# A change to a kernel

A Trainium2 kernel in raw Bass. Each change is traced through the code before it is run; then its result is given, and at the end why.

## The inputs

From the reference program:

~~~python
D_MODEL = 1024
BATCH = 1
SEQ = 2048
DEPTH = 1
GRID_W = 64
FNET_GROUPS = 4
FNET_GROUP_DIM = 128
FNET_WIDTH = FNET_GROUPS * FNET_GROUP_DIM
NA_HEADS = 8
NA_HEAD_DIM = 64
NA_WIDTH = NA_HEADS * NA_HEAD_DIM
NA_ROW_WIN = 8
NA_COL_WIN = 16
RPB_ROWS = 2 * NA_ROW_WIN - 1
RPB_COLS = 2 * NA_COL_WIN - 1
N_BRANCHES = 2
IN_WIDTH = FNET_WIDTH + 3 * NA_WIDTH + N_BRANCHES * D_MODEL
D_FF = 2816
CONV_W = 3
RMS_EPS = 1e-6
kernel_name = "fnet_natten_gated_hybrid_encoder"
_drawn_inputs = setup_inputs
def setup_inputs(seed: int = 0) -> dict:
    key = jax.random.key(seed)
    ks = jax.random.split(key, 16)
    f32 = jnp.float32
    L, D = DEPTH, D_MODEL
    nrm = lambda k, shape, scale: jax.random.normal(k, shape, f32) * scale
    return {
        "x": jax.random.normal(ks[0], (BATCH, SEQ, D), f32),
        "norm1_g": 1.0 + nrm(ks[1], (L, D), 0.05),
        "w_in": nrm(ks[2], (L, D, IN_WIDTH), D ** -0.5),
        "b_gate": nrm(ks[3], (L, N_BRANCHES, D), 0.1),
        "rpb": nrm(ks[4], (L, NA_HEADS, RPB_ROWS, RPB_COLS), 0.5),
        "w_fa": nrm(ks[5], (L, FNET_WIDTH, D), FNET_WIDTH ** -0.5),
        "w_nb": nrm(ks[6], (L, NA_WIDTH, D), NA_WIDTH ** -0.5),
        "w_out": nrm(ks[7], (L, D, D), D ** -0.5),
        "norm2_g": 1.0 + nrm(ks[8], (L, D), 0.05),
        "w_up": nrm(ks[9], (L, D, 2 * D_FF), D ** -0.5),
        "conv_w": nrm(ks[10], (L, CONV_W, 2 * D_FF), CONV_W ** -0.5),
        "conv_b": nrm(ks[11], (L, 2 * D_FF), 0.02),
        "w_down": nrm(ks[12], (L, D_FF, D), D_FF ** -0.5),
        "final_g": 1.0 + nrm(ks[13], (D,), 0.05),
    }
def setup_inputs(seed=0):
    import zlib
    import numpy as np
    out = dict(_drawn_inputs(seed))
    spreads = {}
    factors = {'b_gate': 3.641, 'conv_b': 4.155}
    for name, (base, spread) in spreads.items():
        noise = np.random.default_rng([zlib.crc32(name.encode()), seed]).standard_normal(out[name].shape)
        drawn = base * np.exp(spread * noise) if base else spread * noise
        out[name] = __import__('jax').numpy.asarray(drawn.astype(out[name].dtype))
    for name, factor in factors.items():
        out[name] = (out[name] * factor).astype(out[name].dtype)
    return out
~~~

## The kernel

This version passes the check below. Parts that the changes do not touch are left out, as marked.

~~~python
from contextlib import ExitStack
import numpy as np
import concourse.bass as bass
from concourse import mybir
F32 = mybir.dt.float32
F32R = mybir.dt.float32r
BF16 = mybir.dt.bfloat16
ALU = mybir.AluOpType
ACT = mybir.ActivationFunctionType
AX = mybir.AxisListType
P = 128
D = 1024
SEQ = 2048
KD = D // P
NTOK = SEQ // P
BLK = 512
# ... lines 17 to 20 left out
FNET_W = FNET_GROUPS * FNET_DIM
HEADS, HEAD_DIM = 8, 64
NA_W = HEADS * HEAD_DIM
# ... lines 24 to 26 left out
BANKS = 8
QR, QC = 8, 16
def f32(ap):
    return ap.bitcast(F32)
SPLIT = ((0, 0), (0, 1), (1, 0))
def at_least(engine, sem, value):
    if value > 0:
        engine.wait_ge(sem, value)
class Pool:
    def __init__(self, nc, ctx, tag):
        self.nc, self.ctx, self.tag = nc, ctx, tag
    def sb(self, name, shape, dt=F32):
        return self.ctx.enter_context(self.nc.sbuf_tensor(f"{self.tag}_{name}", shape, dt))
    def banks(self):
        return self.ctx.enter_context(self.nc.psum_tensor(f"{self.tag}_psum", [P, BANKS, BLK], F32))
    def sem(self, name):
        return self.ctx.enter_context(self.nc.semaphore(f"{self.tag}_{name}"))
    def sems(self, name, n):
        return [self.sem(f"{name}{i}") for i in range(n)]
# ... lines 46 to 54 left out
KR, KC = 16, 32
TI, TJ = ROWS // QR, GRID_W // QC
# ... lines 57 to 70 left out
AT_STORES = HEADS // 2 - 1 + TI
# ... lines 72 to 78 left out
def input_phase(nc, const_in, step, steps, low, raw, x, w_in, norm_g, b_gate, eye, rpb, mask, u_out, qT_out, v_out, kT_out, gT_out, gate_w,
                padded, shifted, tables, stored, padded_in):
    RAW, STAGES, XS = 2, 4, 2
    with ExitStack() as ctx:
# ... lines 83 to 86 left out
        wraw = raw[:, 0:RAW * D].rearrange("p (i k q) -> p i k q", i=RAW, k=KD)
        stage = raw[:, RAW * D:RAW * D + STAGES * BLK].rearrange("p (i t) -> p i t", i=STAGES)
        xt = m.sb("xt", [P, XS, D])
# ... lines 90 to 100 left out
        x_in = m.sems("x_in", XS)
# ... lines 102 to 108 left out
        w_in_raw = m.sems("w_in_raw", RAW)
        w_head = m.sem("w_head")
        w_tail = m.sem("w_tail")
        mm_done = m.sem("mm_done")
        evac_done = m.sem("evac_done")
        gate_stored = m.sem("gate_stored")
# ... lines 115 to 138 left out
        def _(sp):
            def load_w(t):
                if t >= RAW:
                    sp.wait_ge(w_tail, t - RAW + 1)
                sp.dma_start(wraw[:, t % RAW], w_in[src_tile[t]]).then_inc(w_in_raw[t % RAW], 16)
# ... lines 144 to 188 left out
            def load_gate(t):
                sp.wait_ge(w_tail, UQVK + t - RAW + 1)
                sp.dma_start(wraw[:, t % RAW], w_in[UQVK + t]).then_inc(w_in_raw[t % RAW], 16)
            def store_gate_w(t):
                sp.wait_ge(w_tail, UQVK + t + 1)
                at_least(sp, gate_stored, 16 * t)
                sp.dma_start(gate_w[t], f32(w[:, :, slot[UQVK + t] - KEPT])).then_inc(gate_stored, 16)
# ... lines 196 to 199 left out
            def table(n):
                j, r, to, at, rows = TABLES[n]
                src = shifted[j].rearrange("h q r c -> h q (r c)")[:, :, at * KC:(at + rows) * KC]
                dst = tables[j, :, r].rearrange("h q r c -> h q (r c)")[:, :, to * KC:(to + rows) * KC]
                sp.dma_start(dst, src).then_inc(padded_in, 16)
# ... lines 205 to 243 left out
            sp.wait_ge(gate_stored, 16 * NS)
            assert n == STORES
        @block.gpsimd
        def _(pool):
            for t in range(UQVK + NG):
                pool.wait_ge(w_head, t + 1)
                nc.gpsimd.tensor_tensor(half(1, t), wraw[:, t % RAW], f32(half(0, t)), ALU.subtract).then_inc(w_tail, 1)
        @block.vector
        def _(dve):
# ... lines 253 to 256 left out
            def head(t):
                dve.wait_ge(w_in_raw[t % RAW], 16 * (t // RAW + 1))
                if free_at[t]:
                    dve.wait_ge(mm_done, free_at[t])
                if UQVK + 2 <= t < UQVK + NS:
                    dve.wait_ge(gate_stored, 16 * (t - UQVK - 1))
                nc.vector.tensor_copy(half(0, t), wraw[:, t % RAW]).then_inc(w_head, 1)
            dve.wait_ge(const_in, 48)
# ... lines 265 to 306 left out
        def _(act):
            act.wait_ge(const_in, 48)
            def evac(n, func, **kw):
                act.wait_ge(mm_done, n + 1)
                if n >= STAGES:
                    act.wait_ge(stored[n % STAGES], 16 * (n // STAGES))
                nc.scalar.activation(stage[:, n % STAGES], ps[:, bank(n)], func, **kw).then_inc(evac_done, 1)
            def stats(t):
                act.wait_ge(x_in[t % XS], 16 * (t // XS + 1))
# ... lines 316 to 321 left out
            def h_heads(t):
                act.wait_ge(x_turned, t + 1)
                for g in range(2):
                    nc.scalar.activation(rows(0, slice(4 * g, 4 * g + 4), t),
                                         ps[:, 2 * (t % 2) + g].rearrange("p (k q) -> p k q", q=P),
                                         ACT.Copy).then_inc(head_done, 1)
# ... lines 328 to 339 left out
            for _ in range(16):
                act.wait_ge(mm_done, n + 1)
                act.wait_ge(stored[n % STAGES], 16 * (n // STAGES))
                nc.scalar.activation(stage[:, n % STAGES].rearrange("p (j b c) -> p j b c", b=QR, c=QC),
                                     ps[:, n % BANKS].rearrange("p (b j c) -> p j b c", b=QR, c=QC)[:, :, ::-1],
                                     ACT.Copy, scale=HEAD_DIM ** -0.5).then_inc(evac_done, 1)
# ... lines 346 to 354 left out
        def _(pe):
            pe.wait_ge(const_in, 48)
# ... lines 357 to 383 left out
            for t in range(NTOK):
# ... lines 385 to 387 left out
                if t == 0:
                    pe.wait_ge(w_tail, 4)
                slab(t, t)
            n = NTOK
            def narrow(t, n):
                pe.wait_ge(w_tail, t + 1)
# ... lines 394 to 398 left out
            pe.wait_ge(w_tail, 12)
# ... lines 400 to 405 left out
            for t in range(NG):
                pe.wait_ge(w_tail, UQVK + t + 1)
# ... lines 408 to 410 left out
def fourier_phase(nc, step, steps, low, raw, qk_in, qT, kT, u, pos_table, chan_table, fnT_out, gate_w, b_gate, gT_out,
                  in_stored, padded_in, stored, gate_stored):
    A = SEQ // P
    CW = 128
# ... lines 415 to 425 left out
    with ExitStack() as ctx:
# ... lines 427 to 430 left out
        st = m.sb("st", [P, A, CW])
# ... lines 432 to 436 left out
        Y = m.sb("Y", [P, 2, A, CW], F32R)
# ... lines 438 to 442 left out
        X = m.sb("X", [P, 2, 2 * XB, 2, P], F32R)
# ... lines 444 to 448 left out
        tab_in, u_in = m.sem("tab_in"), m.sems("u_in", URING)
# ... lines 450 to 453 left out
        gw_in, gate_mm, gate_out = m.sems("gw_in", KEPT), m.sem("gate_mm"), m.sem("gate_out")
# ... lines 455 to 461 left out
        def _(sp):
# ... lines 463 to 465 left out
            def load_u(h):
                if h >= URING:
                    sp.wait_ge(stored, 16 * (h - URING + 1))
                sp.dma_start(ub[:, h % URING], u[h]).then_inc(u_in[h % URING], 16)
            def store_group(g):
                sp.wait_ge(mirror_done, 3 * (g + 1))
                sp.dma_start(fnT_out[g * P:(g + 1) * P, :], flat(g)).then_inc(stored, 16)
# ... lines 473 to 492 left out
            for half in range(2):
                for dst, src in ((qraw, qT), (kraw, kT)):
                    sp.dma_start(dst[half * HEAD_DIM:(half + 1) * HEAD_DIM].rearrange("p r c -> p (r c)"),
                                 src[0:HEAD_DIM, :]).then_inc(qk_in, 16)
# ... lines 497 to 512 left out
        def _(dve):
            V = nc.vector
# ... lines 515 to 524 left out
            def dft16(h):
# ... lines 526 to 550 left out
                V.engine_nop().then_inc(y_ready, 1)
# ... lines 552 to 569 left out
                V.engine_nop().then_inc(y_ready, 1)
# ... lines 571 to 597 left out
        def _(act):
            def tables():
                act.wait_ge(tab_in, 32)
                nc.scalar.activation(ctab[:, 0], craw[:, :], ACT.Copy).then_inc(tab_head, 1)
                nc.scalar.activation(tab[:, 0], traw[:, :], ACT.Copy).then_inc(tab_head, 1)
            def heads(h):
                for e in range(2):
# ... lines 605 to 607 left out
                    nc.scalar.activation(Y[:, 0, e::2], ub[:, h % URING, e::2], ACT.Copy).then_inc(y_head, 1)
            def spectrum(g):
                for j in range(XB):
# ... lines 611 to 614 left out
                    nc.scalar.activation(X[:, 0, 2 * j:2 * j + 2].rearrange("p d r c -> p (d r c)")[:, 0:w],
                                         ps[:, (USES * g + j) % FB, 0:w], ACT.Copy).then_inc(x_head, 1)
            def reals(g):
                for q, (d, w) in enumerate(DS):
# ... lines 619 to 622 left out
                    nc.scalar.activation(real[:, n % 2, 0:w * P], ps[:, (USES * g + XB + 2 * q) % FB, 0:w * P],
                                         ACT.Copy, scale=ORTHO).then_inc(real_done, 1)
            def gates(*units):
                for v in units:
# ... lines 627 to 632 left out
                    act.dma_start(gT_out[t * P:(t + 1) * P, SEQ - BLK:SEQ], sig[:, v % 2]).then_inc(gate_stored, 16)
# ... lines 634 to 660 left out
        def _(pe):
# ... lines 662 to 669 left out
            def gates(*units):
                for v in units:
                    at_least(pe, gw_in[v % KEPT], 16 * (v // KEPT))
                    at_least(pe, gate_out, v - 1)
# ... lines 674 to 719 left out
def fourier_tables():
    A, N = SEQ // P, SEQ
# ... lines 722 to 725 left out
        pos[:, d] = np.concatenate([np.cos(th), -np.sin(th)], 1)
        if 0 < d < 8:
            sign = 1.0 if d == 6 else -1.0
            pos[:, 8 + d] = sign * np.concatenate([np.sin(th), np.cos(th)], 1)
    th = 2 * np.pi * ((b * c) % FNET_DIM) / FNET_DIM
    chan = np.stack([np.cos(th), np.sin(th)], 1)
# ... lines 732 to 739 stand in the diff
    N = HEADS * TILES
    PARTS = 4
    SB, PTB, OB, TB = (0, 1, 2), (3, 4), (5, 6), 7
    with ExitStack() as ctx:
        m = Pool(nc, ctx, "at")
        qraw, kraw = raw_queries(raw)
        size = 2 * SEQ
# ... lines 747 to 760 left out
        v_in, bias_in = m.sems("v_in", 2), [m.sems(f"bias_in{i}_", KINDS) for i in range(2)]
        k_in = m.sem("k_in")
        qk_heads, q_tail, k_tail = (m.sem(x) for x in ("qk_heads", "q_tail", "k_tail"))
# ... lines 764 to 766 left out
        def whole(h):
            return h + 2
# ... lines 769 to 771 left out
        def turn_at(n):
# ... lines 773 to 775 left out
            if pair == HEADS // 2 - 1 and t in (21, 25, 29):
                return pair, (t - 21) // 4
            return None
        block = ctx.enter_context(nc.Block())
        @block.sync
        def _(sp):
            sp.dma_start(ident[:, :], eye).then_inc(const_in, 16)
# ... lines 783 to 790 left out
            def load_raw(h, dst, src, tail, landed):
                sp.wait_ge(tail, whole(h - 1))
                for half in range(2):
                    sp.dma_start(dst[half * HEAD_DIM:(half + 1) * HEAD_DIM].rearrange("p r c -> p (r c)"),
                                 src[h * HEAD_DIM:(h + 1) * HEAD_DIM, :]).then_inc(landed, 16)
            def load(h):
                if h:
                    load_raw(h, qraw, qT, q_tail, qk_in)
                    load_raw(h, kraw, kT, k_tail, k_in)
# ... lines 800 to 805 left out
                load_values(h)
            def store(pair):
                sp.wait_ge(evac, 4 * (pair + 1))
                sp.dma_start(atT_out[pair * P:(pair + 1) * P, :], atT[:, :]).then_inc(stored, 16)
            for h in range(HEADS):
# ... lines 811 to 816 stand in the diff
                sp.wait_ge(evac, 4 * pair + i + 1)
                tokens = slice(i * QR * GRID_W, (i + 1) * QR * GRID_W)
                sp.dma_start(atT_out[pair * P:(pair + 1) * P, tokens],
                             atT[:, i * QR:(i + 1) * QR].rearrange("p r c -> p (r c)")).then_inc(stored, 16)
        @block.gpsimd
        def _(pool):
            G = nc.gpsimd
            up = slice(HEAD_DIM, P)
            for rows, heads in ((slice(0, QR), 3), (slice(QR, ROWS), 2 * PARTS)):
                pool.wait_ge(qk_heads, heads)
                if heads > 3:
                    pool.wait_ge(q_tail, 1)
                G.tensor_tensor(qs[up, 0, rows], qraw[up, rows], f32(qs[up, 0, rows]), ALU.subtract).then_inc(q_tail, 1)
            pool.wait_ge(q_tail, whole(0))
            for h in range(1, HEADS):
                s = h % 2
                pool.wait_ge(qk_heads, 2 * PARTS * h + PARTS)
                if h > 1:
                    pool.wait_ge(k_tail, whole(h - 1))
                G.tensor_tensor(qs[up, s], qraw[up], f32(qs[up, s]), ALU.subtract).then_inc(q_tail, 1)
                pool.wait_ge(qk_heads, 2 * PARTS * (h + 1))
                pool.wait_ge(q_tail, whole(h))
                G.tensor_tensor(kl[:, s], kraw[:, :], f32(kh[:, s]), ALU.subtract).then_inc(k_tail, 1)
        @block.vector
        def _(dve):
            V = nc.vector
# ... lines 843 to 849 left out
            def reduce(n):
# ... lines 851 to 856 left out
                V.tensor_tensor_reduce(out=halves[0], in0=halves[1],
                                       in1=bias_rows(bias[:, h % 2, KIND[j]], KIND[i]), scale=-1.0, scalar=3.0e38,
                                       op0=ALU.add, op1=ALU.min, accum_out=negmax[:, n:n + 1]).then_inc(s_red, 1)
            def copy(n):
# ... lines 861 to 863 left out
                V.tensor_copy(pT[:, n % 3], ps[:, PTB[n % 2]].rearrange("p (k q) -> p k q", k=KT)).then_inc(pT_copied, 1)
            def invert(n):
                dve.wait_ge(p_exp, n + 1)
                V.reciprocal(inverse[:, n:n + 1], total[:, n:n + 1]).then_inc(inverted, 1)
            def first_k_tail(rows, heads):
                dve.wait_ge(qk_heads, heads)
                V.tensor_tensor(kl[:, 0, rows], kraw[:, rows], f32(kh[:, 0, rows]), ALU.subtract).then_inc(k_tail, 1)
# ... lines 871 to 879 left out
        def _(act):
            def qk_head(h, part):
# ... lines 882 to 892 left out
                src = (qraw, kraw)[part // PARTS]
                nc.scalar.activation(dst[:, s, r], src[:, r], ACT.Copy).then_inc(qk_heads, 1)
# ... lines 895 to 900 left out
            def divide(n):
                h, t, _, _ = where(n)
                if n == 0:
                    act.wait_ge(fn_stored, 16 * FNET_GROUPS)
                    act.wait_ge(gate_stored, 16 * 2 * KD)
# ... lines 906 to 913 left out
            def turn(pair, i):
                act.wait_ge(turned, 4 * pair + i + 1)
                if pair and i == 0:
                    act.wait_ge(stored, 16 * pair)
                nc.scalar.activation(
                    atT[:, i * QR:(i + 1) * QR].rearrange("p b (j c) -> p j b c", c=QC),
                    ps[:, TB].rearrange("p (j b c) -> p j b c", b=QR, c=QC)[:, :, ::-1], ACT.Copy).then_inc(evac, 1)
            for part in (PARTS, PARTS + 1, 0, PARTS + 2, PARTS + 3, 1, 2, 3):
                qk_head(0, part)
            for n in range(-4, N + 1):
# ... lines 924 to 928 left out
                if 0 <= n < N:
# ... lines 930 to 932 left out
                    if h + 1 < HEADS and late <= t < late + 2 * PARTS:
                        qk_head(h + 1, t - late)
            turn(HEADS // 2 - 1, TI - 1)
        @block.tensor
        def _(pe):
            def scores(n):
                h, t, i, j = where(n)
                if n == 0:
                    pe.wait_ge(q_tail, 1)
                    pe.wait_ge(k_tail, 1)
                elif t == 0 or n == TJ:
                    pe.wait_ge(q_tail, whole(h))
                    pe.wait_ge(k_tail, whole(h))
# ... lines 946 to 980 left out
            pe.wait_ge(const_in, 48 + 16)
# ... lines 982 to 985 left out
                    transpose(n + 2)
                if n >= 0:
                    values(n)
                    if turn_at(n - 1):
                        turn(*turn_at(n - 1))
# ... lines 991 to 1007 stand in the diff
        wo = m.sb("wo", [P, 2, KD, KD, P], F32R)
        xt = m.sb("xt", [P, 3, D])
        h2 = m.sb("h2", [P, 2, D])
        turned_sb = m.sb("turned", [P, 1, KD, P])
        square = m.sb("square", [P, D], BF16)
        ident = m.sb("ident", [P, P])
        gain = m.sb("gain", [P, KD])
# ... lines 1015 to 1022 stand in the diff
        out_mm, x2_done, sumsq_done, mean_done, root_done, h2_done = (
            m.sem(s) for s in ("out_mm", "x2_done", "sumsq_done", "mean_done", "root_done", "h2_done"))
        turned, evac = m.sem("turned_mm"), m.sem("evac")
        order, mix_at, out_at = [("mix", 0)], [0], []
        for b in range(NBLK):
            for s in range(KD):
                if s < KD - 1 or b < NBLK - 1:
                    mix_at.append(len(order))
                    order.append(("mix", (s + 1) % KD))
                if b == 0:
                    out_at.append(len(order))
                    order.append(("out", s))
        FIRST = mix_at[KD] + KD % 2 + 1
        def raw_w(n):
# ... lines 1037 to 1042 stand in the diff
            return sum(w_slot(q) == w_slot(n) for q in range(n + 1))
        def loads(b, s):
            return (s < KD - 1 or b < NBLK - 1) + (b == 0)
        block = ctx.enter_context(nc.Block())
        @block.sync
# ... lines 1048 to 1054 stand in the diff
                at_least(sp, w_tail, n - 3 if n < FIRST else n - 1)
                kind, t = order[n]
# ... lines 1057 to 1068 stand in the diff
                sp.wait_ge(mix_tail, NBLK * KD)
                sp.wait_ge(hT_stored, 16 * (NTOK // 2))
# ... lines 1071 to 1082 stand in the diff
                    n = b * KD + s
                    at_least(sp, mix_done, n - 1)
                    for branch in range(2):
                        r = branch * D + s * P
                        sp.dma_start(gate[:, n % 2, branch], gT[r:r + P, b * BLK:(b + 1) * BLK]
                                     ).then_inc(g_in[n % 2], 16)
                    for _ in range(loads(b, s)):
                        if count[0] < len(order):
                            load_w()
                for t in range(TPB):
                    n = b * TPB + t
# ... lines 1094 to 1099 stand in the diff
                        load_a(b + 1, 2 * t + 1)
                    elif t == 1:
# ... lines 1102 to 1108 stand in the diff
                    count[0] += 1
                    kind, t = order[n]
                    pool.wait_ge(w_head, n + 1)
                    dst = w[:, :, t % 2] if kind == "mix" else wo[:, :, :, t]
                    nc.gpsimd.tensor_tensor(dst[:, 1], raw_w(n), f32(dst[:, 0]), ALU.subtract).then_inc(w_tail, 1)
# ... lines 1114 to 1124 stand in the diff
                if b < NBLK - 1:
                    for k in range(KA):
                        a_tails(b + 1, k)
        @block.vector
        def _(dve):
            V = nc.vector
            count = [0]
# ... lines 1132 to 1135 left out
            def w_heads(b, s, number):
                for _ in range(number):
                    n = count[0]
                    count[0] += 1
                    kind, t = order[n]
                    dve.wait_ge(w_in_raw[w_slot(n)], 16 * w_turn(n))
                    if kind == "mix":
                        at_least(dve, branch_mm, 2 * (b * KD + s))
                        dst = w[:, 0, t % 2]
                    else:
                        if t == 0:
                            dve.wait_ge(at_stored, 16 * AT_STORES)
                        dst = wo[:, 0, :, t]
                    V.tensor_copy(dst, raw_w(n)).then_inc(w_head, 1)
            def a_heads(b, k):
# ... lines 1151 to 1157 stand in the diff
                at_least(dve, mix_done, n)
                for branch in range(2):
                    dve.wait_ge(branch_mm, 2 * n + branch + 1)
                    V.tensor_tensor(prod[:, branch], ps[:, 2 * (n % 2) + branch], gate[:, n % 2, branch],
                                    ALU.mult).then_inc(multiplied, 1)
                dve.wait_ge(multiplied, 2 * n + 2)
                at_least(dve, mix_tail, n - 1)
                V.tensor_tensor(mix[:, n % 2], prod[:, 0], prod[:, 1], ALU.add).then_inc(mix_done, 1)
            def mix_tails(n):
                dve.wait_ge(mix_head, n + 1)
                V.tensor_tensor(mixed[:, 1, n % KD], mix[:, n % 2], f32(mixed[:, 0, n % KD]),
                                ALU.subtract).then_inc(mix_tail, 1)
            def finish(b, t):
                n = b * TPB + t
                c = slice(n, n + 1)
                dve.wait_ge(x_in[n % 3], 16 * (n // 3 + 1))
                for half in range(2):
                    dve.wait_ge(out_mm, 2 * n + half + 1)
                    part = xt[:, n % 3, half * HALF:(half + 1) * HALF]
                    V.tensor_tensor(part, ps[:, 4 + half], part, ALU.add).then_inc(x2_done, 1)
                dve.wait_ge(sumsq_done, n + 1)
                V.tensor_scalar(mean[:, c], sumsq[:, c], 1.0 / D, EPS, ALU.mult, ALU.add).then_inc(mean_done, 1)
                dve.wait_ge(root_done, n + 1)
                after(V.reciprocal(rstd[:, c], root[:, c]))
                after(V.tensor_scalar(corr[:, c], rstd[:, c], rstd[:, c], mean[:, c], ALU.mult, ALU.mult))
                after(V.tensor_scalar(scale[:, c], corr[:, c], -0.5, 1.5, ALU.mult, ALU.add))
                after(V.tensor_tensor(rstd[:, c], rstd[:, c], scale[:, c], ALU.mult))
# ... lines 1185 to 1195 stand in the diff
                mix_tails(b * KD + KD - 1)
                for t in range(TPB):
                    finish(b, t)
                    if b < NBLK - 1:
                        a_heads(b + 1, 2 * t)
# ... lines 1201 to 1207 stand in the diff
                    act.wait_ge(out_mm, 2 * TPB * (n // KD))
                nc.scalar.activation(mixed[:, 0, n % KD], mix[:, n % 2], ACT.Copy).then_inc(mix_head, 1)
            def stats(n):
                act.wait_ge(x2_done, 2 * n + 2)
                at_least(act, sumsq_done, n)
                nc.scalar.activation(square[:, :], xt[:, n % 3], ACT.Square,
                                     accum_out=sumsq[:, n:n + 1]).then_inc(sumsq_done, 1)
                act.dma_start(x2_out[n * P:(n + 1) * P, :], xt[:, n % 3]).then_inc(x2_stored[n % 3], 16)
                act.wait_ge(mean_done, n + 1)
                nc.scalar.activation(root[:, n:n + 1], mean[:, n:n + 1], ACT.Sqrt).then_inc(root_done, 1)
            def spill(n):
                act.wait_ge(turned, n + 1)
                if n:
                    act.wait_ge(hT_stored, 16 * n)
                for k in range(KD):
                    nc.scalar.activation(turned_sb[:, 0, k], ps[:, 6 + k // 4, (k % 4) * P:(k % 4 + 1) * P], ACT.Copy,
                                         scale=gain[:, k:k + 1]).then_inc(evac, 1)
# ... lines 1225 to 1230 stand in the diff
                    if b and s == 1:
                        spill(b * TPB - 1)
                for t in range(TPB):
                    stats(b * TPB + t)
                    if t:
                        spill(b * TPB + t - 1)
            spill(NTOK - 1)
        @block.tensor
        def _(pe):
            def branches(b, s):
                n = b * KD + s
                pe.wait_ge(w_tail, mix_at[n] + 1)
                for branch in range(2):
                    at_least(pe, multiplied, 2 * (n - 2) + branch + 1)
                    ks = range(branch * KA // 2, (branch + 1) * KA // 2)
                    for k in ks:
                        if s == 0:
                            pe.wait_ge(a_tail, b * KA + k + 1)
                        for a, c in SPLIT:
                            last = nc.tensor.matmul(ps[:, 2 * (n % 2) + branch], w[:, a, s % 2, k], act_s[:, c, k],
# ... lines 1251 to 1253 left out
            def output(b, t):
                n = b * TPB + t
                for half in range(2):
                    at_least(pe, x2_done, 2 * (n - 1) + half + 1)
                    if n == 0:
                        pe.wait_ge(w_tail, out_at[(half + 1) * SPH - 1] + 1)
# ... lines 1260 to 1268 left out
            def turn(n):
                pe.wait_ge(h2_done, n + 1)
                at_least(pe, evac, KD * n)
# ... lines 1272 to 1275 left out
            pe.wait_ge(const_in, 64 + 32)
# ... lines 1277 to 1286 left out
def conv_ffn_phase(nc, const_in, step, steps, x2, hT, w_up, w_down, conv, final_g, hid_d, split_d, out,
                   front, x2_stored, hT_stored, raw_in):
    FK = D_FF // P
    UP = 2 * FK
    PAIRS = FK // 2
    PASSES = 2
    HT = SEQ // PASSES
    KH = KD // 2
    PASS = FK * PASSES
    PER = 7
    UPI = PER * PASS
    MADE = PER * FK
    RING = 4
    HALF = D // 2
    TH = NTOK // 2
    SA, RA, RB = 6, 4, 4
    LAST = PASS - 1
    VAL, GATE = 0, 1
    PREP = 28
    with ExitStack() as ctx:
        m = Pool(nc, ctx, "ff")
        w = m.sb("w", [P, RING, 2, BLK], F32R)
# ... lines 1309 to 1317 stand in the diff
            u = Pool(nc, up, "ff")
            fs = u.sb("fs", [P, KH, BLK])
            with ExitStack() as first:
                wraw = Pool(nc, first, "ff").sb("wraw", [P, 2, PER, BLK])
            again = u.sb("again", [P, PER, 2, BLK], F32R)
# ... lines 1323 to 1336 left out
        w_raw, summed, w_head, w_tail, used = (
            m.sems("w_raw", 2), m.sem("summed"), m.sem("w_head"), m.sem("w_tail"), m.sem("used"))
        split_stored, again_in = m.sems("split_stored", RING), m.sems("again_in", PER)
# ... lines 1340 to 1342 left out
        hid_stored, fix_stored = m.sems("hid_stored", 2), m.sem("fix_stored")
        a_head, a_tail, step_used, bank_done, evicted = (
            m.sem(s) for s in ("a_head", "a_tail", "step_used", "bank_done", "evicted"))
        y_in = m.sem("y_in")
        sumsq_done, mean_done, root_done, y_done, stored = (
            m.sem(s) for s in ("sumsq_done", "mean_done", "root_done", "y_done", "stored"))
# ... lines 1349 to 1358 left out
        X, Y, V, Z, P2, P4, P3 = range(7)
# ... lines 1360 to 1369 left out
        def raws(p, k):
            if p == 0 and k >= 2:
                return early[:, 4 * (k - 2):4 * (k - 2) + 4]
            return st[:, 4 * (k % 2):4 * (k % 2) + 4]
        def raw_d(p, k):
            return st[:, k] if p else early_d[:, k]
        def source(p, i):
# ... lines 1377 to 1384 left out
            return st[:, 4 + k] if p else raws(0, k)[:, 2]
# ... lines 1386 to 1405 left out
        a_in, a_base = raw_in, (48 * PASSES,) * RA
# ... lines 1407 to 1413 left out
        def wait_a(engine, q):
            engine.wait_ge(a_in[q % RA], loaded(q, 0, a_base))
# ... lines 1416 to 1440 left out
        def _(sp):
            def load_pair(n):
                j = n % FK
                if n >= 2:
                    sp.wait_ge(w_tail, PER * (n - 1))
                for kh in range(2):
                    src = w_up[2 * j:2 * j + 2, :, kh * BLK:(kh + 1) * BLK].rearrange("r p c -> p r c")
                    sp.dma_start(wraw[:, n % 2, 4 * kh:4 * kh + 2], src).then_inc(w_raw[n % 2], 16)
            def load_a(p, k):
# ... lines 1450 to 1454 left out
                for s, (kh, blk) in enumerate(((0, 0), (0, 1), (1, 1))):
                    r, t = (KH * kh + k) * P, p * HT + blk * BLK
                    sp.dma_start(dst[:, s], hT[r:r + P, t:t + BLK]).then_inc(raw_in[k], 16)
# ... lines 1458 to 1464 left out
            def store_split(i):
                sp.wait_ge(w_tail, i + 1)
                sp.dma_start(split_d[i], f32(w[:, i % RING])).then_inc(split_stored[i % RING], 16)
            def load_split(i):
# ... lines 1469 to 1471 left out
                else:
                    sp.wait_ge(w_tail, MADE if s >= 3 else MADE - PER)
# ... lines 1474 to 1479 left out
            def load_raw(q):
                p, k = divmod(q, KD2)
                if q >= RA:
                    sp.wait_ge(a_tail, q - RA + 1)
                    sp.wait_ge(w_tail, MADE + q - RB + 1)
# ... lines 1485 to 1493 left out
                for n, (th, kh) in enumerate(pieces(q, 0)):
                    r = (KD2 * kh + k) * P
                    sp.dma_start(a_raw(q)[:, n], hid_d[r:r + P, th * HT:(th + 1) * HT]).then_inc(a_in[q % RA], 16)
                for n, (kh, ch) in enumerate(pieces(q, 1)):
                    r = KD2 * kh + k
                    src = w_down[ch * PAIRS + r // 2][:, r % 2 * HALF:(r % 2 + 1) * HALF]
                    sp.dma_start(b_raw(q)[:, n], src).then_inc(b_in[q % RB], 16)
# ... lines 1501 to 1516 left out
            def store_y(n):
                sp.wait_ge(y_done, n + 1)
                sp.dma_start(out[n * P:(n + 1) * P, :], y[:, n]).then_inc(stored, 16)
# ... lines 1520 to 1522 left out
            sp.dma_start(param[:, 0:UP], conv).then_inc(const_in, 16)
# ... lines 1524 to 1563 left out
            for q in range(2, NQ):
                load_raw(q)
                if q == 4:
                    sp.wait_ge(used, UPI)
                    every = bass.AP(final_g.tensor, final_g.offset, [[0, P], [1, D]])
                    sp.dma_start(gain[:, :], every).then_inc(const_in, 16)
# ... lines 1570 to 1583 left out
            sp.wait_ge(stored, 16 * NTOK)
# ... lines 1585 to 1589 left out
        def split_out(i, part):
            whole = w[:, i % RING, part]
# ... lines 1592 to 1595 left out
        def _(pool):
            def w_tails(i):
                pool.wait_ge(w_head, i + 1)
                nc.gpsimd.tensor_tensor(split_out(i, 1), parts(i), f32(split_out(i, 0)), ALU.subtract).then_inc(w_tail, 1)
# ... lines 1600 to 1605 left out
            pool.wait_ge(w_tail, PER)
# ... lines 1607 to 1612 left out
            for q in range(NQ):
                i = MADE + q
                pool.wait_ge(w_head, i + 1)
                nc.gpsimd.tensor_tensor(w[:, i % RING, 1], b_raw(q)[:, 0], f32(w[:, i % RING, 0]),
                                        ALU.subtract).then_inc(w_tail, 1)
        @block.vector
        def _(dve):
# ... lines 1620 to 1624 left out
            def sums(n):
                raw = wraw[:, n % 2]
# ... lines 1627 to 1633 left out
                T.tensor_tensor(raw[:, 6], raw[:, 4], raw[:, 3], ALU.subtract).then_inc(summed, 1)
            def combine(p, k):
                a, b, d, e = (raws(p, k)[:, s] for s in range(4))
                dve.wait_ge(raw_in[k], 48 * (p + 1))
# ... lines 1638 to 1659 left out
            def u_three(n):
                dve.wait_ge(p_mm, 3 * n + 3)
                dve.wait_ge(u_done, 7 * n + 1)
                T.tensor_tensor(c[:, n % 2, GATE, 0:BLK], c[:, n % 2, VAL, BLK:], bank(n, V), ALU.add).then_inc(u_done, 1)
# ... lines 1664 to 1697 left out
            def first_w_tail(i):
                dve.wait_ge(w_head, i + 1)
                T.tensor_tensor(split_out(i, 1), parts(i), f32(split_out(i, 0)), ALU.subtract).then_inc(w_tail, 1)
            def product(n):
                dve.wait_ge(silu_done, n + 1)
                dve.wait_ge(conv_done, 2 * n + 2)
                T.tensor_tensor(c[:, n % 2, VAL], val, gate, ALU.mult).then_inc(prod_done, 1)
# ... lines 1705 to 1712 left out
            def hid_tail(q):
                dve.wait_ge(a_head, q + 1)
                T.tensor_tensor(hid[:, q % SA, 1], a_raw(q)[:, 0], f32(hid[:, q % SA, 0]),
                                ALU.subtract).then_inc(a_tail, 1)
# ... lines 1717 to 1738 left out
            def normalise(n):
                s = slice(n, n + 1)
                if n == 0:
                    dve.wait_ge(const_in, 96 + 32)
# ... lines 1743 to 1762 left out
            dve.wait_ge(const_in, 96 + 16)
# ... lines 1764 to 1837 left out
        def _(act):
            def w_heads(i):
                act.wait_ge(summed, i // PER + 1)
                at_least(act, used, i - RING + 1)
                if i >= RING:
                    act.wait_ge(split_stored[i % RING], 16 * (i // RING))
                nc.scalar.activation(split_out(i, 0), parts(i), ACT.Copy).then_inc(w_head, 1)
            def hid_head(q):
# ... lines 1846 to 1853 left out
                nc.scalar.activation(hid[:, q % SA, 0], a_raw(q)[:, 0], ACT.Copy).then_inc(a_head, 1)
            def down_head(q):
# ... lines 1856 to 1865 left out
                nc.scalar.activation(w[:, i % RING, 0], b_raw(q)[:, 0], ACT.Copy).then_inc(w_head, 1)
# ... lines 1867 to 1871 left out
            def heads(p, first, last):
                for i in range(first, last):
# ... lines 1874 to 1884 left out
                    nc.scalar.activation(place(i)[:, 0], source(p, i), ACT.Copy).then_inc(c_head, 1)
            def first_product(n):
# ... lines 1887 to 1889 left out
                nc.scalar.activation(c[:, n % 2, VAL, 0:BLK], bank(n, X), ACT.Copy).then_inc(first_in, 1)
# ... lines 1891 to 1896 left out
            def silu(n):
                act.wait_ge(conv_done, 2 * n + 1)
                nc.scalar.activation(gate, gate, ACT.Silu).then_inc(silu_done, 1)
# ... lines 1900 to 1906 left out
            for k in range(KH):
                w_heads(k)
                if k == 2:
                    for s in range(3):
                        act.wait_ge(x2_stored[s], 16 * len(range(s, NTOK, 3)))
                    act.wait_ge(hT_stored, 16 * NTOK)
                heads(0, 4 * k, 4 * k + 4)
            act.wait_ge(const_in, 96 + 16)
# ... lines 1915 to 1957 left out
        def _(pe):
# ... lines 1959 to 1965 left out
            def four(n, k):
# ... lines 1967 to 1970 left out
                else:
                    pe.wait_ge(w_tail, i + 1)
# ... lines 1973 to 1985 left out
            def second(n, s):
# ... lines 1987 to 1990 left out
                else:
                    pe.wait_ge(w_tail, i + 1)
# ... lines 1993 to 2008 left out
            def down(p):
# ... lines 2010 to 2014 left out
                for ks in groups:
                    pe.wait_ge(a_tail, p * KD2 + ks[-1] + 1)
                    pe.wait_ge(w_tail, MADE + p * KD2 + ks[-1] + 1)
# ... lines 2018 to 2038 left out
def encoder_layer(nc, x, w_in, norm1_g, b_gate, rpb, w_mix, w_out, norm2_g, w_up, w_down, conv, final_g,
# ... lines 2040 to 2042 left out
    u, v = scratch("u", FNET_GROUPS, P, NTOK, FNET_DIM), scratch("v", HEADS, 4 * GRID_W, ROWS // 4, HEAD_DIM)
    qT, kT = scratch("qT", NA_W, SEQ), scratch("kT", NA_W, SEQ)
    gT = scratch("gT", 2 * D, SEQ)
    fnT, atT = scratch("fnT", FNET_W, SEQ), scratch("atT", NA_W, SEQ)
    x2, hT = scratch("x2", SEQ, D), scratch("hT", D, SEQ)
    padded = scratch("padded", 2, HEADS, REL_R, REL_C)
    shifted = scratch("shifted", KINDS, HEADS, QC, REL_R, KC)
    tables = scratch("tables", KINDS, HEADS, QR, QC, TAB_R, KC)
    hidden = scratch("hidden", D_FF, SEQ)
    split = scratch("split", 7 * (D_FF // P), P, 2, BLK)
    gate_w = scratch("gate_w", 2 * KD, P, 2, KD, P)
    with ExitStack() as outer:
        const_in = Pool(nc, outer, "in").sem("const_in")
        step, steps = Pool(nc, outer, "in").sem("step"), [0]
        qk_in = Pool(nc, outer, "at").sem("qk_in")
# ... lines 2058 to 2077 stand in the diff
    return w.reshape(KD, P, -1, P).transpose(2, 1, 0, 3)
def kernel(x, norm1_g, w_in, b_gate, rpb, w_fa, w_nb, w_out, norm2_g, w_up, conv_w, conv_b, w_down, final_g):
    import concourse.bacc as _bacc
    from concourse.bass_utils import run_bass_kernel_spmd as _run
    x, norm1_g, w_in, b_gate, rpb, w_fa, w_nb, w_out, norm2_g, w_up, conv_w, conv_b, w_down, final_g = (
        np.asarray(a) for a in (x, norm1_g, w_in, b_gate, rpb, w_fa, w_nb, w_out, norm2_g, w_up, conv_w, conv_b,
# ... lines 2084 to 2086 left out
    layout = {
        "x": x.reshape(SEQ, D),
        "w_in": column_tiles(w_in[0]),
# ... lines 2090 to 2092 left out
        "w_mix": column_tiles(np.concatenate([w_fa[0], w_nb[0]], axis=0)),
# ... lines 2094 to 2109 left out
    args.append(nc.dram_tensor("out_0_dram", (SEQ, D), F32, kind="ExternalOutput").ap())
# ... lines 2111 to 2113 left out
~~~

## The check

Each version is built for the chip and then run in the instruction-level simulator with its race detector on. The run must end, and the outputs must be finite and agree with the reference within bounds. A version can fail by a data race, a semaphore race, a deadlock, NaN or inf, wrong values, a read of memory that it has not written, or a refusal by the build. The simulator fills memory that was never written with NaN and refuses most reads of bytes that still belong to an earlier tile.

## Change 1, to the kernel above

~~~diff
--- before.py
+++ after.py
@@ -732,8 +732,11 @@
     return pos.astype(np.float32), chan.astype(np.float32)
 def window_mask():
     return np.full((P, 2 * HEADS * REL_R * REL_C // P), NEG, np.float32)
+def mixer_raws(raw):
+    return (raw[:, 0:4 * BLK].rearrange("p (i q) -> p i q", i=4),
+            raw[:, 4 * BLK:8 * BLK].rearrange("p (i k q) -> p i k q", i=2, k=KD))
 def attention_phase(nc, const_in, low, raw, qk_in, qT, kT, v, tables, eye, atT_out,
-                    fn_stored, gate_stored, stored):
+                    fn_stored, gate_stored, stored, fnT, w_mix, mo_w_in, mo_a_in):
     KT = KR * KC // P
     VG = ROWS // 4
     TILES = TI * TJ
@@ -811,6 +814,13 @@
                 load(h)
                 if h >= 4 and h % 2 == 0:
                     store((h - 4) // 2)
+            sp.wait_ge(q_tail, whole(HEADS - 1))
+            sp.wait_ge(k_tail, whole(HEADS - 1))
+            araw, wraw = mixer_raws(raw)
+            sp.dma_start(wraw[:, 0], w_mix[0]).then_inc(mo_w_in[0], 16)
+            for k in range(4):
+                sp.dma_start(araw[:, k], fnT[k * P:(k + 1) * P, 0:BLK]).then_inc(mo_a_in[k], 16)
+            sp.dma_start(wraw[:, 1], w_mix[1]).then_inc(mo_w_in[1], 16)
             pair = HEADS // 2 - 1
             store(pair - 1)
             for i in range(TI):
@@ -991,17 +1001,16 @@
             turn(HEADS // 2 - 1, TI - 1)
 def mixer_output_phase(nc, const_in, step, steps, x, fnT, atT, gT, w_mix, w_out, norm_g, eye, x2_out, hT_out,
                        front, x2_stored, hT_stored, raw_in,
-                       at_stored):
+                       at_stored, w_in_raw, a_in):
     KA = (FNET_W + NA_W) // P
     HALF = D // 2
     SPH = HALF // P
     with ExitStack() as ctx:
         m = Pool(nc, ctx, "mo")
-        araw = front[:, 0:4 * BLK].rearrange("p (i q) -> p i q", i=4)
-        wraw = front[:, 4 * BLK:8 * BLK].rearrange("p (i k q) -> p i k q", i=2, k=KD)
-        gate = front[:, 8 * BLK:12 * BLK].rearrange("p (i b q) -> p i b q", i=2, b=2)
-        prod = front[:, 12 * BLK:14 * BLK].rearrange("p (i q) -> p i q", i=2)
-        mix = front[:, 14 * BLK:16 * BLK].rearrange("p (i q) -> p i q", i=2)
+        araw, wraw = mixer_raws(front[0])
+        gate = front[1][:, 0:4 * BLK].rearrange("p (i b q) -> p i b q", i=2, b=2)
+        prod = front[1][:, 4 * BLK:6 * BLK].rearrange("p (i q) -> p i q", i=2)
+        mix = front[1][:, 6 * BLK:8 * BLK].rearrange("p (i q) -> p i q", i=2)
         act_s = m.sb("act", [P, 2, KA, BLK], F32R)
         mixed = m.sb("mixed", [P, 2, KD, BLK], F32R)
         w = m.sb("w", [P, 2, 2, KA, P], F32R)
@@ -1015,8 +1024,7 @@
         sumsq, mean, root, rstd, corr, scale = (
             m.sb(s, [P, NTOK]) for s in ("sumsq", "mean", "root", "rstd", "corr", "scale"))
         ps = m.banks()
-        a_in, w_in_raw, g_in, x_in = (
-            m.sems("a_in", 4), m.sems("w_in", 4), m.sems("g_in", 2), m.sems("x_in", 3))
+        g_in, x_in = m.sems("g_in", 2), m.sems("x_in", 3)
         a_head, a_tail, w_head, w_tail = (m.sem(s) for s in ("a_head", "a_tail", "w_head", "w_tail"))
         branch_mm, multiplied, mix_done, mix_head, mix_tail = (
             m.sem(s) for s in ("branch_mm", "multiplied", "mix_done", "mix_head", "mix_tail"))
@@ -1037,6 +1045,10 @@
             if n < FIRST and n % 4 >= 2:
                 return h2[:, n % 2].rearrange("p (k q) -> p k q", q=P)
             return wraw[:, n % 2]
+        def raw_a(n):
+            if 4 <= n < KA:
+                return xt[:, (n - 4) // 2, n % 2 * BLK:(n % 2 + 1) * BLK]
+            return araw[:, n % 4]
         def w_slot(n):
             return n % 4 if n < FIRST else n % 2
         def w_turn(n):
@@ -1048,7 +1060,7 @@
         def _(sp):
             sp.dma_start(ident[:, :], eye).then_inc(const_in, 16)
             sp.dma_start(gain[:, :], norm_g).then_inc(const_in, 16)
-            count = [0]
+            count = [2]
             def load_w():
                 n = count[0]
                 count[0] += 1
@@ -1057,12 +1069,11 @@
                 sp.dma_start(raw_w(n), (w_mix if kind == "mix" else w_out)[t]).then_inc(w_in_raw[w_slot(n)], 16)
             def load_a(b, k):
                 n = b * KA + k
-                at_least(sp, a_tail, n - 3)
-                if n == KA // 2:
-                    sp.wait_ge(at_stored, 16 * AT_STORES)
+                if n >= KA:
+                    sp.wait_ge(a_tail, n - 3)
                 src = fnT if k < KA // 2 else atT
                 r = (k % (KA // 2)) * P
-                sp.dma_start(araw[:, n % 4], src[r:r + P, b * BLK:(b + 1) * BLK]).then_inc(a_in[n % 4], 16)
+                sp.dma_start(raw_a(n), src[r:r + P, b * BLK:(b + 1) * BLK]).then_inc(a_in[n % 4], 16)
             def load_quadrants():
                 sp.wait_ge(a_tail, NBLK * KA)
                 sp.wait_ge(w_tail, len(order))
@@ -1071,12 +1082,12 @@
                 for k in range(KD // 2):
                     for i, (half, blk) in enumerate(((0, 0), (0, 1), (1, 1))):
                         r = (KD // 2 * half + k) * P
-                        sp.dma_start(front[:, (4 * k + i) * BLK:(4 * k + i + 1) * BLK],
+                        c = 4 * (k % 2) + i
+                        sp.dma_start(front[k // 2][:, c * BLK:(c + 1) * BLK],
                                      hT_out[r:r + P, blk * BLK:(blk + 1) * BLK]).then_inc(raw_in[k], 16)
-            load_w()
-            for k in range(KA):
+            sp.wait_ge(at_stored, 16 * AT_STORES)
+            for k in range(KA // 2, KA):
                 load_a(0, k)
-            load_w()
             load_w()
             for b in range(NBLK):
                 for s in range(KD):
@@ -1094,6 +1105,8 @@
                     at_least(sp, h2_done, n - 2)
                     if n >= 3:
                         sp.wait_ge(x2_stored[n % 3], 16 * (n // 3))
+                    else:
+                        sp.wait_ge(a_tail, KA)
                     sp.dma_start(xt[:, n % 3], x[n * P:(n + 1) * P, :]).then_inc(x_in[n % 3], 16)
                     if b < NBLK - 1:
                         load_a(b + 1, 2 * t)
@@ -1102,7 +1115,7 @@
                         load_quadrants()
         @block.gpsimd
         def _(pool):
-            count = [0]
+            count = [1]
             def w_tails(number):
                 for _ in range(number):
                     n = count[0]
@@ -1114,11 +1127,8 @@
             def a_tails(b, k):
                 n = b * KA + k
                 pool.wait_ge(a_head, n + 1)
-                nc.gpsimd.tensor_tensor(act_s[:, 1, k], araw[:, n % 4], f32(act_s[:, 0, k]),
+                nc.gpsimd.tensor_tensor(act_s[:, 1, k], raw_a(n), f32(act_s[:, 0, k]),
                                         ALU.subtract).then_inc(a_tail, 1)
-            w_tails(1)
-            for k in range(KA):
-                a_tails(0, k)
             for b in range(NBLK):
                 for s in range(KD):
                     w_tails(loads(b, s))
@@ -1151,7 +1161,10 @@
                 n = b * KA + k
                 dve.wait_ge(a_in[n % 4], 16 * (n // 4 + 1))
                 at_least(dve, branch_mm, 2 * KD * b)
-                V.tensor_copy(act_s[:, 0, k], araw[:, n % 4]).then_inc(a_head, 1)
+                V.tensor_copy(act_s[:, 0, k], raw_a(n)).then_inc(a_head, 1)
+            def first_a_tail(k):
+                dve.wait_ge(a_head, k + 1)
+                V.tensor_tensor(act_s[:, 1, k], raw_a(k), f32(act_s[:, 0, k]), ALU.subtract).then_inc(a_tail, 1)
             def gated(b, s):
                 n = b * KD + s
                 dve.wait_ge(g_in[n % 2], 32 * (n // 2 + 1))
@@ -1185,11 +1198,14 @@
                 at_least(dve, turned, n - 1)
                 V.tensor_scalar(h2[:, n % 2], xt[:, n % 3], rstd[:, c], None, ALU.mult).then_inc(h2_done, 1)
             w_heads(0, 0, 1)
+            count[0] += 1
+            dve.wait_ge(w_head, 1)
+            V.tensor_tensor(w[:, 1, 0], raw_w(0), f32(w[:, 0, 0]), ALU.subtract).then_inc(w_tail, 1)
             for k in range(KA):
-                a_heads(0, k)
+                first_a_tail(k)
             for b in range(NBLK):
                 for s in range(KD):
-                    w_heads(b, s, loads(b, s))
+                    w_heads(b, s, loads(b, s) - (b == s == 0))
                     gated(b, s)
                     if s:
                         mix_tails(b * KD + s - 1)
@@ -1201,7 +1217,9 @@
                         a_heads(b + 1, 2 * t + 1)
         @block.scalar
         def _(act):
-            act.wait_ge(const_in, 64 + 32)
+            def first_a_head(k):
+                act.wait_ge(a_in[k % 4], 16 * (k // 4 + 1))
+                nc.scalar.activation(act_s[:, 0, k], raw_a(k), ACT.Copy).then_inc(a_head, 1)
             def mix_heads(n):
                 act.wait_ge(mix_done, n + 1)
                 if n >= KD:
@@ -1225,6 +1243,14 @@
                 act.wait_ge(evac, KD * (n + 1))
                 act.dma_start(hT_out.rearrange("(k p) t -> p k t", p=P)[:, :, n * P:(n + 1) * P],
                               turned_sb[:, 0]).then_inc(hT_stored, 16)
+            for k in range(KA // 2):
+                first_a_head(k)
+            act.wait_ge(w_in_raw[1], 16)
+            act.wait_ge(w_head, 1)
+            nc.scalar.activation(w[:, 0, 1], raw_w(1), ACT.Copy).then_inc(w_head, 1)
+            for k in range(KA // 2, KA):
+                first_a_head(k)
+            act.wait_ge(const_in, 64 + 32)
             for b in range(NBLK):
                 for s in range(KD):
                     mix_heads(b * KD + s)
@@ -1309,9 +1335,9 @@
         param = m.sb("param", [P, 64, 4])
         edge = m.sb("edge", [P, 4, 64])
         edge_p, edge_c, edge_n, fix = (edge[:, i, 0:n] for i, n in enumerate((UP, UP, UP, FK)))
-        st = front[:, 0:8 * BLK].rearrange("p (i q) -> p i q", i=8)
-        a_near = front[:, 0:8 * BLK].rearrange("p (i n t) -> p i n t", i=2, n=2)
-        c = front[:, 8 * BLK:16 * BLK].rearrange("p (s r t) -> p s r t", s=2, r=2)
+        st = front[0].rearrange("p (i q) -> p i q", i=8)
+        a_near = front[0].rearrange("p (i n t) -> p i n t", i=2, n=2)
+        c = front[1].rearrange("p (s r t) -> p s r t", s=2, r=2)
         vg = m.sb("vg", [P, 2, HT])
         val, gate = vg[:, 0], vg[:, 1]
         with ExitStack() as up:
@@ -2058,20 +2084,21 @@
         in_stored, padded_in = Pool(nc, outer, "in").sems("stored", 4), Pool(nc, outer, "in").sem("padded_in")
         fn_stored, gate_stored = Pool(nc, outer, "ft").sem("stored"), Pool(nc, outer, "ft").sem("gate_stored")
         at_stored = Pool(nc, outer, "at").sem("stored")
+        raw = Pool(nc, outer, "in").sb("raw", [P, 2 * SEQ])
+        mo_w_in, mo_a_in = Pool(nc, outer, "mo").sems("w_in", 4), Pool(nc, outer, "mo").sems("a_in", 4)
         with ExitStack() as ctx:
             low = Pool(nc, ctx, "in").sb("low", [P, LOW], F32R)
-            raw = Pool(nc, ctx, "in").sb("raw", [P, 2 * SEQ])
             input_phase(nc, const_in, step, steps, low, raw, x, w_in, norm1_g, b_gate, eye, rpb, mask, u, qT, v, kT, gT,
                         gate_w, padded, shifted, tables, in_stored, padded_in)
             fourier_phase(nc, step, steps, low, raw, qk_in, qT, kT, u, pos_table, chan_table, fnT, gate_w, b_gate, gT,
                           in_stored, padded_in, fn_stored, gate_stored)
             attention_phase(nc, const_in, low, raw, qk_in, qT, kT, v, tables, eye, atT,
-                            fn_stored, gate_stored, at_stored)
-        front = Pool(nc, outer, "mo").sb("front", [P, 16 * BLK])
+                            fn_stored, gate_stored, at_stored, fnT, w_mix, mo_w_in, mo_a_in)
+        front = (raw, Pool(nc, outer, "mo").sb("front", [P, 8 * BLK]))
         x2_stored, hT_stored = Pool(nc, outer, "mo").sems("x2_stored", 3), Pool(nc, outer, "mo").sem("hT_stored")
         raw_in = Pool(nc, outer, "ff").sems("raw_in", KD // 2)
         mixer_output_phase(nc, const_in, step, steps, x, fnT, atT, gT, w_mix, w_out, norm2_g, eye, x2, hT,
-                           front, x2_stored, hT_stored, raw_in, at_stored)
+                           front, x2_stored, hT_stored, raw_in, at_stored, mo_w_in, mo_a_in)
         conv_ffn_phase(nc, const_in, step, steps, x2, hT, w_up, w_down, conv, final_g, hidden, split, out,
                        front, x2_stored, hT_stored, raw_in)
 def column_tiles(w):
~~~

### Trace

1. The hunks in order.
   - `mixer_raws(raw)`: araw is raw blocks 0-3, wraw is blocks 4-7. `attention_phase` takes fnT, w_mix and two semaphore lists.
   - Attention SP: six prefetch DMAs into `raw`, after q_tail and k_tail waits, before `store(2)`.
   - Mixer: `front` becomes a pair. `a_in` and `w_in` semaphores come from outside. `raw_a` puts n=4..7 in `xt`.
   - Mixer SP: count starts at 2, the `a_tail` wait is dropped for n < 8, one `at_stored` wait stands in front, quadrants index `front[k // 2]`, and the first three x loads wait `a_tail` 8.
   - Pool: count starts at 1; the first tails are gone.
   - DVE: makes weight tail 0 and the eight first activation tails.
   - ACT: makes the eight first activation heads and weight head 1; the const_in wait moves after them.
   - FFN views use `front[0]` and `front[1]`. `raw` moves to the outer stack; `front` shrinks to 8 blocks.

2. Space. `raw` is 2*SEQ*4 = 16 KiB, the new `front` 8*512*4 = 16 KiB, together the old 32 KiB. In the first three phases `raw` and `low` only swap order. No growth in SBUF. Eight semaphores live longer; the total cannot be formed.

3. Are the readers of `raw` finished when attention prefetches? `whole(7)` = 9. q_tail gets 2 for head 0 and 7 for heads 1..7. k_tail likewise ends at 9. The last Pool k tail follows `pool.wait_ge(qk_heads, 2 * PARTS * (h + 1))` = 64, so every ACT head has read raw too. This closes.

4. Is fnT written before it is read there? `divide(0)` holds `act.wait_ge(fn_stored, 16 * FNET_GROUPS)`. ACT issues the late qk_heads for head 7 after that, Pool follows them, and SP waits for Pool. Closed through the q_tail wait.

5. Can the earlier SP wait deadlock against `store(2)`? SP has issued store(0) and store(1) inside the loop. Only turn(3, 0) waits stored 48, and it comes at t=21 in the last pair, which is in head 7. Heads for h=7 are made while h=6 runs. SP is released first, so no cycle appears in the printed lines.

6. Indices. order[0] = mix 0, order[1] = mix 1, order[2] = out 0. The prefetch fills `wraw[:, 0]` and `wraw[:, 1]` with w_mix[0] and w_mix[1], incrementing w_in 0 and 1, as `w_slot` expects. SP then loads n=2 into h2 slot 0. Quadrant k=2, i=0 was block 8 and is now `front[1]` block 0; k=3, i=2 was 14 and is now block 6. These agree. `early` is defined in left-out lines.

7. xt reuse. n=4 goes to xt[:,0,0:512], n=7 to xt[:,1,512:1024]. The x loads for n < 3 wait `a_tail` 8, after DVE has read all `raw_a`, and ACT heads precede those tails. Closed by `sp.wait_ge(a_tail, KA)`.

8. Early write of `w[:, 0, 1]` by ACT, before any wait on at_stored. Could it overwrite atT while its stores read it? With the visible shapes, `w[:, 0, 0]`, `w[:, 0, 1]` and `w[:, 1, 0]` are consecutive 4 KiB pieces. The earlier version already wrote the first and third before at_stored. An 8 KiB atT that touched the middle piece would touch one of them. No new overlap for an atT outside `low`; its allocation is left out.

9. The a_in semaphores. The attention phase issues `sp.dma_start(araw[:, k], ...).then_inc(mo_a_in[k], 16)`. In the mixer, SP issues `load_a(0, 4)` with `a_in[n % 4]`, that is a_in[0] again. Formerly `at_least(sp, a_tail, n - 3)` asked a_tail 1 first, so a_in[0] had been waited on at 16. Now n=4 skips it because n < KA. Is another order present? SP waits evac and then `at_stored` 112. Neither depends on the completion of the a_in[0] DMA, whose first waiter is `first_a_head(0)` in the mixer: `act.wait_ge(a_in[k % 4], 16)`.
   Each DMA adds its 16 in pieces as its engines finish. The Trainium skill's DMA page says two DMAs in flight that share a semaphore can let a wait pass before the first has landed, and that completion is not FIFO per issuing engine. So DMA n=4 can supply part of the 16 that ACT takes for n=0. The same holds for a_in[1], [2] and [3] with n=5, 6, 7. A block boundary does not supply this order: the phases keep DMA waits across it (fn_stored, at_stored, raw_in). The long gap makes a mix unlikely in time but orders nothing.
   The surrounding code guards exactly this elsewhere, as in `at_least(sp, gate_stored, 16 * t)` before the next store. The suspicion stands.

10. The w_tail semaphore with two incrementing engines. DVE makes head 0 (w_head 1), waits w_head 1, and makes tail 0 (w_tail +1). ACT waits w_head 1 and makes head 1 (w_head 2). Pool starts at n=1, waits w_head 2, and makes tail 1 (w_tail +1). Does Pool's increment follow DVE's? ACT depends only on DVE's head 0, not tail 0; Pool depends on w_head alone. DVE tail 0 and Pool tail 1 are unordered.
   PE's `pe.wait_ge(w_tail, mix_at[n] + 1)` with n=0 is a wait for 1. Either increment meets it. SP's load for n=4 also waits w_tail 1, and would overwrite wraw slot 0 while DVE may still read `raw_w(0)`. For PE the data is later covered by `pe.wait_ge(a_tail, ...)`, since DVE issues first_a_tail after tail 0, but the w_tail wait itself remains ambiguous. A second race of the same kind.

11. The other shared counters. w_head: DVE head 0, ACT head 1 after w_head 1, DVE head 2 after first_a_tail(7), whose a_head 8 follows ACT head 1. Ordered. a_head for block 1 comes from DVE after all eight from ACT; a_tail from Pool follows those heads. a_in for n=8 waits a_tail 5, so slot 0 is consumed. w_in_raw[1] for n=5 waits w_tail 2, which needs Pool's tail 1 and hence ACT's wait. Ordered.

12. Operand legality. DVE subtraction uses fp32 SBUF inputs as the Pool form did. ACT Copy into F32R is used elsewhere. No PSUM bank changes.

13. Weighing. Raw-buffer reuse, xt reuse and the quadrant mapping close. Two orderings do not: a_in[0..3] gets a second DMA before the first is known complete, and w_tail gets unordered increments from DVE and Pool under a wait for 1. Both are structural and hold on every schedule. The data race through SP's n=4 load is a consequence of the second. The likely first report is a semaphore race in the first trips of the mixer phase.

Verdict before the run: it fails with a semaphore race (chance of passing: 7 in 100).

### Result

The version failed with a data race.

~~~text
RaceCondition: Single-core race (core 0)
WRITE(mo_w) without proper synchronization with prior op READ(at_atT) that updates at_stored to 80, but this WRITE only waited on at_stored >= 48. The prior op is SDMA packets on HWDGE queue of SP (qSPDynamicHW) engines 0,1,2,3,4,5,6,7,8,9,10,11,12,13,14,15 (#533 on engine 0).
Prior Instruction I-5933 :  SP DMACopy wait:S[at_evac]>=14 out=[dt.float32@atT_set+786944:[[2048, 128], [1, 512]]] in=[dt.float32@at_atT_set+512:[[2048, 128], [1, 512]]] queue=qSPDynamicHW mode=Copy oob_is_err=True cce_op=AluOpType.bypass single_packet=False ant_dge_precooked=True  update:S[at_stored]+=16
Current Instruction I-10508 : DVE TensorCopy wait:S[mo_w_in0]>=16 out=[dt.float32r@mo_w_set:[[4096, 128], [1, 1024]]] in=[dt.float32@in_raw_set+2048:[[4096, 128], [1, 1024]]]  update:S[mo_w_head]++1
~~~

## Trying a fix

The message sets DVE's write of mo_w, `w_heads(0, 0, 1)`, against an SP store still reading at_atT. That store raises at_stored to 80; DVE is known to follow only 48. Before the change, weight 0 was loaded after the atT stores on SP's queue. In each ring its write followed their reads, so w_in 0 at 16 covered them. The prefetch `sp.dma_start(wraw[:, 0], w_mix[0])` now precedes those stores, so step 8's comparison with the earlier version fails. DVE must wait for all AT_STORES before writing `w`; ACT's head 1 and Pool's tail 1 follow through w_head. SP's own wait orders neither. Steps 9 and 10 remain separate faults: SP must see each prefetched a_in at 16 before reusing it, and Pool must start after DVE's tail 0.

~~~diff
--- before.py
+++ after.py
@@ -1072,4 +1072,6 @@
                 if n >= KA:
                     sp.wait_ge(a_tail, n - 3)
+                else:
+                    sp.wait_ge(a_in[n % 4], 16)
                 src = fnT if k < KA // 2 else atT
                 r = (k % (KA // 2)) * P
@@ -1130,4 +1132,5 @@
                 nc.gpsimd.tensor_tensor(act_s[:, 1, k], raw_a(n), f32(act_s[:, 0, k]),
                                         ALU.subtract).then_inc(a_tail, 1)
+            pool.wait_ge(w_tail, 1)
             for b in range(NBLK):
                 for s in range(KD):
@@ -1198,4 +1201,5 @@
                 at_least(dve, turned, n - 1)
                 V.tensor_scalar(h2[:, n % 2], xt[:, n % 3], rstd[:, c], None, ALU.mult).then_inc(h2_done, 1)
+            dve.wait_ge(at_stored, 16 * AT_STORES)
             w_heads(0, 0, 1)
             count[0] += 1
~~~

DVE's wait orders every early write of `w` after the atT reads. The a_in waits put each second increment after the first 16, and Pool's wait puts tail 1 after tail 0. All awaited events come from work already issued or independent of the waiter, so no cycle appears. No space or count changes. The remaining risk is ACT's early write of `act_s`: with stacked allocation, 32 KiB of `mixed` separates it from `w`, more than atT spans. Passing is likely. Chance of passing: 84 in 100.

The patched version passed the check.

The run confirms that the reported race is cured; the patched version was not run on a chip. "Steps 9 and 10 remain separate faults" is false for step 9: SP waits the full `at_stored` before `load_a(0, 4)`, so step 9 names no fault and the added a_in wait is redundant. DVE's first work and ACT's head 1 no longer overlap the stores; activation heads 4 to 7 did not before either, since SP issues their loads after the full `at_stored`. That `act_s` is clear of atT rests on the message, which shows atT rows of 8 KiB overlapping `w`, and on the tensors being stacked in the printed order, with `mixed` between `act_s` and `w`. No hunk was tested alone.

## Why change 1 failed

The Trainium skill's DMA page says that within one queue of one SDMA engine, a later descriptor's completion guarantees that an earlier one has finished reading. With 128 partitions each of these DMAs uses all 16 engines. A full `w_in_raw[0]` therefore covered the stores' reads while `load_w()` for n=0 was issued after them. On a chip the failing version has the same missing order and could store weights into `atT_out`; not run.

The trace in hindsight. Step 8 went wrong: "The earlier version already wrote the first and third before at_stored." It took the absence of an `at_stored` wait as proof that the overlap was harmless, and never asked what ordered the old write.

Step 9 is also false. SP waits the full `at_stored` before `load_a(0, 4)`. The stores follow the prefetches on the same 16 engines, and the DMA page says that a semaphore increment lands only after every earlier write from that engine. The prefetches' `a_in` increments are therefore in. Step 13 repeats this suspicion, and its forecast of a semaphore race as the first report was wrong: the run reported a data race on the bytes that step 8 had cleared.

Step 10 names a second fault, which the message does not report: unordered DVE and Pool increments of `w_tail` under a wait for 1. An increment that a wait does not count is safe when it comes after the wait or after the increments that the wait counted. The patched version gives that order with `pool.wait_ge(w_tail, 1)`.

To carry over. When a prefetch moves ahead of stores on the same DMA queue, check every consumer of its semaphore for writes into bytes that those stores read, since the old queue position may have been the only order.
